# A change to a kernel

A Trainium2 kernel in raw Bass. Each change is traced through the code before it is run; then its result is given, and at the end why.

## The inputs

From the reference program:

~~~python
D_MODEL = 2048
BATCH = 1
SEQ = 256
DEPTH = 1
HEAD_DIM = 64
SWA_Q_HEADS = D_MODEL // (2 * HEAD_DIM)
SWA_KV_HEADS = max(1, SWA_Q_HEADS // 8)
SWA_GROUP = SWA_Q_HEADS // SWA_KV_HEADS
SWA_WINDOW = 128
SWA_BLOCK = 128
MOBA_HEADS = D_MODEL // (2 * HEAD_DIM)
MOBA_BLOCK = 256
MOBA_TOPK = 3
MOBA_Q_CHUNK = 32
N_HEADS = SWA_Q_HEADS + MOBA_HEADS
D_SWA = SWA_Q_HEADS * HEAD_DIM
D_SWA_KV = SWA_KV_HEADS * HEAD_DIM
D_MOBA = MOBA_HEADS * HEAD_DIM
D_MIX = D_SWA + D_MOBA
D_QKV = D_SWA + 2 * D_SWA_KV + 3 * D_MOBA
SPLIT_POINTS = [D_SWA, D_SWA + D_SWA_KV, D_SWA + 2 * D_SWA_KV,
                D_SWA + 2 * D_SWA_KV + D_MOBA, D_SWA + 2 * D_SWA_KV + 2 * D_MOBA]
REL_BUCKETS = 32
REL_MAX_DISTANCE = 2048
N_GROUPS = 4
EXPERTS_PER_GROUP = 8
N_EXPERTS = N_GROUPS * EXPERTS_PER_GROUP
D_EXPERT = 512
EXPERT_TOPK = 2
EPS = 1e-6
NEG = -1e30
SCALE = 1.0 / math.sqrt(HEAD_DIM)
kernel_name = 'hybrid_swa_sink_moba_hmoe_adaln'
_drawn_inputs = setup_inputs
def setup_inputs(seed: int = 0) -> dict:
    key = jax.random.key(seed)
    ks = jax.random.split(key, 20)
    def nrm(k, shape, scale):
        return jax.random.normal(k, shape, jnp.float32) * scale
    d = D_MODEL
    return {
        'x': nrm(ks[0], (BATCH, SEQ, d), 1.0),
        'c': nrm(ks[1], (BATCH, d), 1.0),
        'rel_bias': nrm(ks[2], (REL_BUCKETS, N_HEADS), 0.5),
        'w_ada': nrm(ks[3], (DEPTH, d, 6 * d), 0.5 * d ** -0.5),
        'b_ada': nrm(ks[4], (DEPTH, 6 * d), 0.1),
        'norm1_g': 1.0 + nrm(ks[5], (DEPTH, d), 0.02),
        'norm2_g': 1.0 + nrm(ks[6], (DEPTH, d), 0.02),
        'w_qkv': nrm(ks[7], (DEPTH, d, D_QKV), d ** -0.5),
        'attn_sinks': nrm(ks[8], (DEPTH, SWA_Q_HEADS), 0.5),
        'swa_out_g': 1.0 + nrm(ks[9], (DEPTH, D_SWA), 0.02),
        'moba_out_g': 1.0 + nrm(ks[10], (DEPTH, D_MOBA), 0.02),
        'w_o': nrm(ks[11], (DEPTH, D_MIX, d), D_MIX ** -0.5),
        'w_group': nrm(ks[12], (DEPTH, d, N_GROUPS), d ** -0.5),
        'b_group': nrm(ks[13], (DEPTH, N_GROUPS), 0.01),
        'w_expert_router': nrm(ks[14], (DEPTH, d, N_EXPERTS), d ** -0.5),
        'b_expert_router': nrm(ks[15], (DEPTH, N_EXPERTS), 0.01),
        'w_gate': nrm(ks[16], (DEPTH, N_EXPERTS, d, D_EXPERT), d ** -0.5),
        'w_up': nrm(ks[17], (DEPTH, N_EXPERTS, d, D_EXPERT), d ** -0.5),
        'w_down': nrm(ks[18], (DEPTH, N_EXPERTS, D_EXPERT, d), D_EXPERT ** -0.5),
        'final_g': 1.0 + nrm(ks[19], (d,), 0.02),
    }
def setup_inputs(seed=0):
    import zlib
    import numpy as np
    out = dict(_drawn_inputs(seed))
    spreads = {}
    factors = {'norm1_g': 6.597,
     'norm2_g': 4.979,
     'attn_sinks': 8.0,
     'swa_out_g': 8.0,
     'moba_out_g': 8.0,
     'b_group': 8.0,
     'b_expert_router': 27.238,
     'final_g': 8.372}
    for name, (base, spread) in spreads.items():
        noise = np.random.default_rng([zlib.crc32(name.encode()), seed]).standard_normal(out[name].shape)
        drawn = base * np.exp(spread * noise) if base else spread * noise
        out[name] = __import__('jax').numpy.asarray(drawn.astype(out[name].dtype))
    for name, factor in factors.items():
        out[name] = (out[name] * factor).astype(out[name].dtype)
    return out
~~~

## The kernel

This version passes the check below. Parts that the changes do not touch are left out, as marked.

~~~python
import math
from contextlib import ExitStack
import numpy as np
import concourse.bass as bass
from concourse import mybir
F32 = mybir.dt.float32
I32 = mybir.dt.int32
ALU = mybir.AluOpType
ACT = mybir.ActivationFunctionType
AX = mybir.AxisListType
P = 128
D = 2048
T = 256
H = T // P
KT = D // P
HD = 64
NHA, NHB = 16, 16
NH = NHA + NHB
KVA = 2
WINDOW = 128
BUCKETS = 32
MAX_DIST = 2048
G, EPG = 4, 8
E = G * EPG
FE = 512
NR = G + E
SLOTS = 64
EPS = 1e-6
NEG = -1e30
LOW = -3.0e38
SCALE = 1.0 / math.sqrt(HD)
RING = 8
SLOT = 4096
CW = 256
QKV_CHUNKS = (NHA * HD + 2 * KVA * HD + 3 * NHB * HD) // CW
WO_CHUNKS = D // CW
ADA_CHUNKS = KT // 2
SH1, SC1, G1, SH2, SC2, G2 = range(6)
UL = 384
EXP_CHUNKS = 6
def rel_bucket(dist):
    n = np.maximum(dist, 0)
    exact = BUCKETS // 2
    nf = np.maximum(n, 1).astype(np.float32)
    large = exact + (np.log(nf / np.float32(exact)) / np.float32(math.log(MAX_DIST / exact))
                     * np.float32(BUCKETS - exact)).astype(np.int32)
    return np.where(n < exact, n, np.minimum(large, BUCKETS - 1))
GROUP = ([(0, k) for k in range(4)] + [(1, k) for k in range(4)] + [(0, 4), (0, 5)] + [(2, k) for k in range(4)]
         + [(1, 4), (1, 5)] + [(3, k) for k in range(4)] + [(2, 4), (2, 5), (3, 4), (3, 5)])
GU_AT = [GROUP.index((i, 0)) for i in range(4)]
DN_AT = [GROUP.index((i, 4)) for i in range(4)]
GU_END = [k + 4 for k in GU_AT]
DN_END = [k + 2 for k in DN_AT]
C_ID, C_TRI, C_ONE = 0, P, 2 * P
C_IOTA = 3 * P
C_DG = C_IOTA + SLOTS
C_DE = C_DG + G
C_REV = C_DE + EPG
C_N = C_REV + P
def constants():
    c = np.zeros((P, C_N), np.float32)
    c[:, C_ID:C_ID + P] = np.eye(P)
    c[:, C_TRI:C_TRI + P] = np.triu(np.ones((P, P)), 1)
    c[:, C_ONE:C_ONE + P] = 1.0
    c[:, C_IOTA:C_IOTA + SLOTS] = np.arange(SLOTS)
    c[:, C_DG:C_DG + G] = np.arange(G, 0, -1)
    c[:, C_DE:C_DE + EPG] = np.arange(EPG, 0, -1)
    c[:, C_REV:C_REV + P] = np.eye(P)[::-1]
    dist = 255 - np.arange(UL)
    line = np.zeros((BUCKETS, 2 * UL), np.float32)
    line[rel_bucket(dist), np.arange(UL)] = (dist >= 0)
    bad = np.zeros((NH, UL), np.float32)
    bad[:NHA, (dist < 0) | (dist >= WINDOW)] = NEG
    bad[NHA:, dist < 0] = NEG
    line[:, UL:] = bad
    return c, line
def stream_plan():
    order = [("ada", (part, j), "pe") for part in (SH1, SC1) for j in range(ADA_CHUNKS)]
    vec = [("adv", (part, j), "dve") for part in (G1, SH2, SC2) for j in range(ADA_CHUNKS)]
    done = 0
    for c in range(QKV_CHUNKS):
        order.append(("qkv", c, "pe"))
        upto = min(len(vec), (c + 1) * len(vec) // (QKV_CHUNKS - 2))
        order += vec[done:upto]
        done = upto
    order += [("bias", 0, "bias"), ("bias", 1, "bias"), ("x", 0, "x")]
    for c in range(WO_CHUNKS):
        order += [("wo", c, "pe"), ("adv", (G2, c), "dve")]
    number = {(k, i): n for n, (k, i, _) in enumerate(order)}
    seen, free = {}, []
    for _, _, who in order:
        seen[who] = seen.get(who, 0) + 1
        free.append((who, seen[who]))
    return order, number, free
def layer_kernel(nc, x, c, rel_bias, w_ada, b_ada, norm1_g, norm2_g, w_qkv, attn_sinks, swa_out_g,
                 moba_out_g, w_o, w_group, b_group, w_router, b_router, w_gate, w_up, w_down,
                 final_g, cst_d, line_d, out):
    order, number, free_at = stream_plan()
    N0 = len(order)
    PE0 = sum(who == "pe" for _, _, who in order)
    assert N0 % 2 == 0
    S0 = N0 % RING
    x_v = x[0].rearrange("(h p) n -> p h n", p=P)
    out_v = out[0].rearrange("(h p) n -> p h n", p=P)
    ada_v = w_ada[0].rearrange("(p t) n -> p t n", t=KT)
    qkv_v = w_qkv[0].rearrange("(t p) n -> p t n", p=P)
    wo_v = w_o[0].rearrange("(t p) n -> p t n", p=P)
    gate_v = w_gate[0].rearrange("e (p t) n -> e p t n", t=KT)
    up_v = w_up[0].rearrange("e (p t) n -> e p t n", t=KT)
    down_v = w_down[0].rearrange("e (k p) n -> e p k n", p=P)
    u_scr = nc.dram_tensor("u_scr", [NH, UL], F32, kind="Internal").ap()
    m_scr = nc.dram_tensor("m_scr", [6, D], F32, kind="Internal").ap()
    with ExitStack() as ctx:
        def sb(name, n, dt=F32):
            return ctx.enter_context(nc.sbuf_tensor(name, [P, n], dt))
        def sem(name):
            return ctx.enter_context(nc.semaphore(name))
        ring = sb("ring", RING * SLOT)
        r1 = sb("r1", H * D)
        r2 = sb("r2", H * D)
        r3 = sb("r3", H * D)
        W = sb("W", 7424)
        cst = sb("cst", C_N)
        vrow = sb("vrow", P)
        gy = sb("gy", H * CW)
        idr = sb("idr", H * P)
        sq = sb("sq", 2 * T)
        sm = sb("sm", 640)
        ovi = sb("ovi", 1, I32)
        PS = ctx.enter_context(nc.psum_tensor("PS", [P, 8, 512], F32))
        def slot(s):
            return ring[:, s * SLOT:(s + 1) * SLOT]
        x1 = r1[:, :].rearrange("p (h n) -> p h n", h=H)
        qT = r1[:, :].rearrange("p (b t) -> p b t", t=T)
        hT = r2[:, :].rearrange("p (k t) -> p k t", t=T)
        yT = hT
        kTb = r3[:, :].rearrange("p (b t) -> p b t", t=T)
        h2T = kTb
        acc = r3[:, :].rearrange("p (h n) -> p h n", h=H)
        fgb = r2[:, 0:D]
        VW = (KVA + NHB) * HD
        v_sb = W[:, 0:H * VW].rearrange("p (h n) -> p h n", h=H)
        o = H * VW
        kTa = W[:, o:o + 2 * KVA * T].rearrange("p (b t) -> p b t", t=T)
        o += 2 * KVA * T
        L = W[:, o:o + 4 * 384].rearrange("p (b t) -> p b t", b=4)
        PT = W[:, o + 4 * 384:o + 8 * 384].rearrange("p (b t) -> p b t", b=4)
        ada_acc = W[:, o:o + D]
        mrow = W[:, o + D:o + D + 512]
        brow = W[:, o + D + 512:o + D + 1024]
        line = W[0:NH, o:o + 2 * UL]
        relb = W[0:BUCKETS, o + 2 * UL:o + 2 * UL + NH]
        u_sb = W[0:NH, o + 2 * UL + NH:o + 3 * UL + NH]
        g1b = W[:, 0:D]
        wr = W[:, o - 4 * T:o - 4 * T + KT * NR].rearrange("p (t n) -> p t n", n=NR)
        lgT = W[0:NR, o - 4 * T + KT * NR:o - 4 * T + KT * NR + T]
        RT0 = o
        yd = W[:, 0:D]
        EQ = W[:, 2048:2560].rearrange("p (h n) -> p h n", h=H)
        selr = W[:, 2560:3072].rearrange("p (h n) -> p h n", h=H)
        selg = W[:, 3072:3584].rearrange("p (h n) -> p h n", h=H)
        selT = W[:, 3584:3840]
        ex, den, rc, sg, hid = [W[:, 3840 + T * i:3840 + T * (i + 1)] for i in range(5)]
        hidT = W[:, 5120:5376].rearrange("p (b n) -> p b n", b=2)
        g2b = W[:, 5376:5376 + D]
        junk = W[:, 0:D]
        ident = cst[:, C_ID:C_ID + P]
        rev = cst[:, C_REV:C_REV + P]
        tri = cst[:, C_TRI:C_TRI + P]
        ones = cst[:, C_ONE:C_ONE + P]
        iota = cst[:, C_IOTA:C_IOTA + SLOTS]
        at = [0]
        def small(n):
            at[0] += n
            assert at[0] <= 640
            return sm[:, at[0] - n:at[0]]
        ssum, rstd = small(H), small(H)
        cT, cE = small(KT), small(KT)
        g1T, goT, g2T = small(KT), small(KT), small(KT)
        g1goT = sm[:, at[0] - 3 * KT:at[0] - KT]
        A1, B1, A2, B2 = small(KT), small(KT), small(KT), small(KT)
        sink = small(NHA)
        nmx, psum_, rden = (small(NH * 2).rearrange("p (h t) -> p h t", t=2) for _ in range(3))
        esink = small(NHA * 2).rearrange("p (h t) -> p h t", t=2)
        part = small(H * WO_CHUNKS).rearrange("p (h c) -> p h c", h=H)
        over = small(H * E).rearrange("p (h e) -> p h e", h=H)
        posx, gatex = (small(H * (E + 4)).rearrange("p (h e) -> p h e", h=H) for _ in range(2))
        posm, gates = posx[:, :, 0:E], gatex[:, :, 0:E]
        rb = W[:, RT0 - 4 * T + KT * NR + T:RT0 - 4 * T + KT * NR + T + NR]
        assert KT * NR + T + NR <= 4 * T
        rt_at = [RT0]
        def rt(*dims):
            n = int(np.prod(dims))
            v = W[:, rt_at[0]:rt_at[0] + n]
            rt_at[0] += n
            names = "abc"[:len(dims)]
            if len(dims) == 1:
                return v
            spec = "p (" + " ".join(names) + ") -> p " + " ".join(names)
            return v.rearrange(spec, **dict(zip(names, dims)))
        R_lg, R_goh, R_t4, R_ge, R_x = rt(H, NR), rt(H, G), rt(H, G), rt(H, G), rt(H, G, EPG)
        R_in, R_in2, R_o1, R_o2, R_t8 = (rt(H, EPG) for _ in range(5))
        R_gm, R_v1, R_v2, R_m, R_e2, R_w1 = (rt(H) for _ in range(6))
        R_mem = rt(H, E)
        F_h = slot(6).rearrange("p (k t) -> p k t", t=T)
# ... lines 206 to 232 left out
        ex_ok, silu_st, hid_ok, hd_ps, hidT_ok = sem("ex_ok"), sem("silu_st"), sem("hid_ok"), sem("hd_ps"), sem("hidT_ok")
        st_ps, selT_ok, yd_ok, sc_ps, acc_ok = sem("st_ps"), sem("selT_ok"), sem("yd_ok"), sem("sc_ps"), sem("acc_ok")
        fb_in, fb_up, fb_ex, fb_hid, fb_tps, fb_tok, fb_dn, fb_acc, fb_ht, fb_hps, fb_link = (
            [sem(f"fb{i}") for i in range(11)])
        fb_y = sem("fb_y")
        fg_in = sem("fg_in")
        fin_in, f_ss, f_ms, f_rt, f_r, o_ok, o_out = (sem("fin_in"), sem("f_ss"), sem("f_ms"), sem("f_rt"),
                                                    sem("f_r"), sem("o_ok"), sem("o_out"))
        v_ch, a_ch = sem("v_ch"), sem("a_ch")
        def on_ring(eng, kind, i):
            n = number[kind, i]
            eng.wait_ge(landed[n % RING], 16 * (n // RING + 1))
            return slot(n % RING)
        def chain(eng, s):
            n = [0]
            def link(ins):
                n[0] += 1
                ins.then_inc(s, 1)
                eng.wait_ge(s, n[0])
            return link
        MADE = [SH1, SC1, G1, SH2, SC2, G2]
        SUM_AFTER = {}
# ... lines 255 to 258 left out
        NQ = NHA * HD // CW
        BQ, BK, BV = NQ + 1, NQ + 1 + NHB * HD // CW, NQ + 1 + 2 * NHB * HD // CW
        CPB = CW // P
        block = ctx.enter_context(nc.Block())
        def quadrant_rows(pt_):
            return bass.AP(b_ada.tensor, b_ada.offset + pt_ * D, [[512, 4], [0, 32], [1, 512]])
# ... lines 265 to 275 left out
            def read_by(sp, who, count):
                s, each = {"pe": (pe_chunk, 1), "dve": (accd, 2), "bias": (lg_ok, NH // 2), "x": (xr_ok, 1)}[who]
                sp.wait_ge(s, each * count)
            def load(n, dst, src):
                if n >= RING:
                    who, count = free_at[n - RING]
                    read_by(sp, who, count)
                sp.dma_start(dst, src).then_inc(landed[n % RING], 16)
# ... lines 284 to 299 left out
            def expert_chunk(e, k, s):
                if k < 4:
                    v = (gate_v, up_v)[k % 2]
                    t0 = (k // 2) * (KT // 2)
                    return (slot(s).rearrange("p (t n) -> p t n", n=FE), v[e, :, t0:t0 + KT // 2, :])
                return (slot(s).rearrange("p (t n) -> p t n", n=D), down_v[e, :, 2 * (k - 4):2 * (k - 4) + 2, :])
# ... lines 306 to 333 left out
        def _(pool):
# ... lines 335 to 359 left out
            pool.wait_ge(rl_ps, 1)
            nc.gpsimd.tensor_copy(r3[:, :], r1[:, :]).then_inc(acc_ok, 1)
            pool.dma_start(g2b, bass.AP(m_scr.tensor, m_scr.offset + G2 * D, [[0, P], [1, D]])).then_inc(fin_in, 16)
            pool.wait_ge(pe_chunk, PE0 + 24 * (E // 4 - 1) + GU_END[3])
            pool.dma_start(fgb, bass.AP(final_g.tensor, final_g.offset, [[0, P], [1, D]])).then_inc(fg_in, 16)
        @block.scalar
        def _(act):
            A = nc.scalar
# ... lines 368 to 411 left out
            def exps(h):
                act.wait_ge(nm_ok, h + 1)
                A.activation(L[:, h % 4, 0:T], L[:, h % 4, 0:T], ACT.Exp, bias=nmx[:, h, 0:1],
                             accum_out=psum_[:, h, 0:1])
                last = A.activation(L[:, h % 4, T:384], L[:, h % 4, T:384], ACT.Exp, bias=nmx[:, h, 1:2],
                                    accum_out=psum_[:, h, 1:2])
                if h < NHA:
                    last = A.activation(esink[:, h, :], nmx[:, h, :], ACT.Exp, bias=sink[:, h:h + 1])
                last.then_inc(p_ok, 1)
            def pt_evac(h):
                act.wait_ge(pt_ps, h + 1)
                if h >= 4:
                    act.wait_ge(y_ps, (h - 4) // 2 + 1)
                A.activation(PT[:, h % 4, :], PS[:, 2 + h % 2, 0:384], ACT.Copy).then_inc(pt_ok, 1)
            def squares(b):
                act.wait_ge(y_ok, b + 1)
                if b >= 2:
                    act.wait_ge(yss_ps, b - 1)
                A.activation(sq[:, b % 2 * T:(b % 2 + 1) * T], yT[:, b, :], ACT.Square).then_inc(sq_ok, 1)
# ... lines 431 to 468 left out
            def hg_evac(g):
                for i in range(0, KT // 2, 2):
                    act.wait_ge(ga_ps, 8 * g + i + 1)
                    for t in (2 * i, 2 * i + 1):
                        last = A.activation(hT[:, t, :], PS[:, 2, t % 2 * T:(t % 2 + 1) * T], ACT.Identity,
                                            scale=A2[:, t:t + 1], bias=B2[:, t:t + 1])
                    last.then_inc(hg_act, 1)
            def selT_evac(p):
                act.wait_ge(st_ps, p + 1)
                A.activation(selT, PS[:, 2, 0:T], ACT.Copy).then_inc(selT_ok, 1)
            with act.Fori(0, E // 4) as g:
                hg_evac(g)
                def exp_gate(i):
                    act.wait_ge(pe_chunk, PE0 + 24 * g + GU_END[i])
                    if i:
                        act.wait_ge(hid_ok, 4 * g + i)
                    A.activation(ex, PS[:, i % 2, 0:T], ACT.Exp, scale=-1.0).then_inc(ex_ok, 1)
                def hidT_evac(i):
                    act.wait_ge(hd_ps, 4 * g + i + 1)
                    A.activation(hidT, PS[:, 3, 0:T].rearrange("p (b n) -> p b n", b=2), ACT.Copy).then_inc(hidT_ok, 1)
# ... lines 489 to 500 left out
            with act.If(n_over > 0):
                with act.Fori(0, E) as e:
                    for h in range(H):
# ... lines 504 to 506 left out
                        A.activation(F_hT, PS[:, 2, :], ACT.Copy).then_inc(fb_tok, 1)
                act.wait_ge(fb_acc, 8 * E)
            for h in range(H):
                for ch in range(4):
                    act.wait_ge(acc_ok, 8 * (E // 2 - 1) + 4 * h + ch + 2)
                    A.activation(F_ex, acc[:, h, 512 * ch:512 * ch + 512], ACT.Square,
                                 accum_out=part[:, h, ch:ch + 1]).then_inc(f_ms, 1)
                    act.wait_ge(f_ms, 4 * h + ch + 1)
                act.wait_ge(f_rt, h + 1)
                A.activation(rstd[:, h:h + 1], rstd[:, h:h + 1], ACT.Sqrt).then_inc(f_r, 1)
        @block.vector
        def _(dve):
            V = nc.vector
            link = chain(dve, v_ch)
            def mean_sq(dst, src, n):
                link(V.tensor_scalar(dst, src, 1.0 / n, EPS, ALU.mult, ALU.add))
# ... lines 523 to 533 left out
            for h in range(H):
                V.tensor_scalar(idr[:, h * P:(h + 1) * P], ident, rstd[:, h:h + 1], None, ALU.mult).then_inc(id_ok, 1)
            for i in range(1, KT // 2, 2):
                dve.wait_ge(tr_ps, i + 1)
                V.tensor_copy(hT[:, 2 * i:2 * i + 2, :], PS[:, i % 4, :].rearrange("p (k t) -> p k t", k=2)).then_inc(tr_dve, 1)
            def mod_row(i):
                dve.wait_ge(*((brow1_in, 32) if i < 2 else (brow_in, 16 * (i - 1))))
                if i > 2:
                    dve.wait_ge(mod_out, 16 * (i - 2))
                V.tensor_tensor(mrow, PS[:, 6, :], sq[:, :] if i == 1 else brow, ALU.add).then_inc(mod_ok, 1)
# ... lines 544 to 559 left out
            def ada_chunk(pt_, j):
                w = on_ring(dve, "adv", (pt_, j)).rearrange("p (t n) -> p t n", t=2)
                for r in range(2):
                    t = 2 * j + r
                    if t == 0:
                        if pt_ != G1:
                            dve.wait_ge(mod_ps, MADE.index(pt_) - 2)
                        ins = V.tensor_scalar(ada_acc, w[:, 0, :], cT[:, 0:1], None, ALU.mult)
                    else:
                        dve.wait_ge(accd, ada_n[0])
# ... lines 570 to 576 left out
                dve.wait_ge(mod_ps, i + 1)
                mod_row(2 + i)
            def logits(h):
                dve.wait_ge(s_ps, h + 1)
                if h % 16 == 0:
                    n = number["bias", h // 16]
                    dve.wait_ge(landed[n % RING], 16 * (n // RING + 1))
                if h >= 4:
                    dve.wait_ge(pt_ps, h - 3)
                B = slot(number["bias", h // 16] % RING).rearrange("p (h k) -> p h k", h=16)[:, h % 16, :]
                low = sink[:, h:h + 1] if h < NHA else LOW
                V.tensor_tensor_reduce(out=L[:, h % 4, 0:T], in0=PS[:, h % 2, 0:T], in1=B, scale=1.0, scalar=low,
                                       op0=ALU.add, op1=ALU.max, accum_out=nmx[:, h, 0:1])
                V.tensor_tensor_reduce(out=L[:, h % 4, T:384], in0=PS[:, h % 2, T:384], in1=B[:, P:T], scale=1.0,
                                       scalar=low, op0=ALU.add, op1=ALU.max, accum_out=nmx[:, h, 1:2]).then_inc(lg_ok, 1)
                dve.wait_ge(lg_ok, h + 1)
                V.tensor_scalar(nmx[:, h, :], nmx[:, h, :], -1.0, None, ALU.mult).then_inc(nm_ok, 1)
            def normalise(h):
                dve.wait_ge(p_ok, h + 1)
                if h < NHA:
                    link(V.tensor_tensor(psum_[:, h, :], psum_[:, h, :], esink[:, h, :], ALU.add))
                link(V.reciprocal(rden[:, h, :], psum_[:, h, :]))
                V.tensor_scalar(L[:, h % 4, 0:T], L[:, h % 4, 0:T], rden[:, h, 0:1], None, ALU.mult)
                V.tensor_scalar(L[:, h % 4, T:384], L[:, h % 4, T:384], rden[:, h, 1:2], None, ALU.mult).then_inc(pn_ok, 1)
            def y_evac(b):
                dve.wait_ge(y_ps, b + 1)
                V.tensor_copy(yT[:, b, :], PS[:, 4 + b % 2, 0:T]).then_inc(y_ok, 1)
            dve.wait_ge(small_in, 32)
            for h in range(NH + 4):
                if h < NH:
                    logits(h)
                if 1 <= h <= NH:
                    normalise(h - 1)
                if h >= 5 and h % 2 == 1:
                    y_evac((h - 5) // 2)
            dve.wait_ge(yss_ps, NH // 2)
            for i in range(2):
                ins = V.tensor_scalar(sq[:, i * T:(i + 1) * T], PS[:, 6 + i, 0:T], 1.0 / (NHA * HD), EPS, ALU.mult, ALU.add)
            ins.then_inc(yms_ok, 1)
            dve.wait_ge(yrt_ok, 1)
            link(V.reciprocal(sq[:, :], sq[:, :]))
            dve.wait_ge(y_ok, NH // 2)
            for b in range(KT):
                i = b // (KT // 2)
                V.scalar_tensor_tensor(yT[:, b, :], yT[:, b, :], goT[:, b:b + 1], sq[:, i * T:(i + 1) * T],
                                       ALU.mult, ALU.mult).then_inc(yn_ok, 1)
            gyv = gy[:, :].rearrange("p (h n) -> p h n", h=H)
            for cc in range(WO_CHUNKS):
                dve.wait_ge(pe_chunk, 2 * ADA_CHUNKS + QKV_CHUNKS + cc + 1)
                if cc == 0:
                    dve.wait_ge(xr_ok, 1)
                    dve.wait_ge(mod_in, 16 * 3)
                cols = slice(cc * CW, (cc + 1) * CW)
                gb = g1b[:, cols].unsqueeze(1).to_broadcast([P, H, CW])
                link(V.tensor_tensor(gyv, PS[:, cc % 4, :].rearrange("p (h n) -> p h n", h=H), gb, ALU.mult))
                ins = V.tensor_tensor(x1[:, :, cols], x1[:, :, cols], gyv, ALU.add)
                ins.then_inc(x1_ok, 1)
                ada_chunk(G2, cc)
            dve.wait_ge(x1_ss, WO_CHUNKS)
            link(V.reduce_sum(ssum, part, axis=AX.X))
            V.tensor_scalar(rstd, ssum, 1.0 / D, EPS, ALU.mult, ALU.add).then_inc(ms_ok, 1)
            dve.wait_ge(rt_ok, 2)
            link(V.reciprocal(rstd, rstd))
            for h in range(H):
                V.tensor_scalar(idr[:, h * P:(h + 1) * P], ident, rstd[:, h:h + 1], None, ALU.mult).then_inc(id_ok, 1)
            dve.wait_ge(mod_in, 16 * 3)
            V.scalar_tensor_tensor(A2, A2, 1.0, g2T, ALU.add, ALU.mult).then_inc(ab_ok, 1)
            dve.wait_ge(ab_ok, 2)
            for i in range(1, KT // 2, 2):
                dve.wait_ge(tr_ps, KT // 2 + i + 1)
                for t in (2 * i, 2 * i + 1):
                    last = V.tensor_scalar(h2T[:, t, :], PS[:, i % 4, t % 2 * T:(t % 2 + 1) * T], A2[:, t:t + 1],
                                           B2[:, t:t + 1], ALU.mult, ALU.add)
                last.then_inc(tr_dve, 1)
            dve.wait_ge(mod_ps, 4)
            mod_row(5)
            link(V.memset(posx[:, :, E:E + 4], -1.0))
            link(V.memset(gatex[:, :, E:E + 4], 0.0))
            dve.wait_ge(rw_in, 64)
            dve.wait_ge(rt_ps, 1)
            dve.wait_ge(mod_out, 16 * 4)
            link(V.tensor_tensor(R_lg, PS[:, 5, 0:H * NR].rearrange("p (h n) -> p h n", h=H),
                                 rb.unsqueeze(1).to_broadcast([P, H, NR]), ALU.add))
            def first_largest(dst, val, desc, n, top, tmp):
                link(V.reduce_max(top, val, axis=AX.X))
                link(V.tensor_tensor(tmp, val, top.unsqueeze(2).to_broadcast([P, H, n]), ALU.is_equal))
                link(V.tensor_tensor(tmp, tmp, desc.unsqueeze(1).to_broadcast([P, H, n]), ALU.mult))
                link(V.reduce_max(R_m, tmp, axis=AX.X))
                link(V.tensor_tensor(dst, tmp, R_m.unsqueeze(2).to_broadcast([P, H, n]), ALU.is_equal))
            grp = R_lg[:, :, 0:G]
            first_largest(R_goh, grp, cst[:, C_DG:C_DG + G], G, R_gm, R_t4)
            V.tensor_tensor(R_ge, grp, R_gm.unsqueeze(2).to_broadcast([P, H, G]), ALU.subtract).then_inc(ge_in, 1)
            for h in range(H):
                link(V.tensor_tensor(R_x[:, h], R_lg[:, h, G:NR].rearrange("p (g e) -> p g e", g=G),
                                     R_goh[:, h].unsqueeze(2).to_broadcast([P, G, EPG]), ALU.mult))
                link(V.reduce_sum(R_in[:, h], R_x[:, h].rearrange("p g e -> p e g"), axis=AX.X))
            desc = cst[:, C_DE:C_DE + EPG]
            first_largest(R_o1, R_in, desc, EPG, R_v1, R_t8)
            link(V.scalar_tensor_tensor(R_in2, R_o1, LOW, R_in, ALU.mult, ALU.add))
            first_largest(R_o2, R_in2, desc, EPG, R_v2, R_t8)
            V.tensor_tensor(R_e2, R_v2, R_v1, ALU.subtract).then_inc(e2_in, 1)
            link(V.tensor_tensor(R_t8, R_o1, R_o2, ALU.add))
            def by_group(dst, val):
                for h in range(H):
                    ins = V.tensor_tensor(dst[:, h].rearrange("p (g e) -> p g e", g=G),
                                          R_goh[:, h].unsqueeze(2).to_broadcast([P, G, EPG]),
                                          val[:, h].unsqueeze(1).to_broadcast([P, G, EPG]), ALU.mult)
                return ins
            by_group(R_mem, R_t8).then_inc(mem_ok, 1)
            dve.wait_ge(ge_ok, 1)
            link(V.reduce_sum(R_gm, R_ge, axis=AX.X))
            link(V.reciprocal(R_gm, R_gm))
            dve.wait_ge(e2_ok, 1)
            link(V.tensor_scalar_add(R_w1, R_e2, 1.0))
            link(V.reciprocal(R_w1, R_w1))
            link(V.tensor_tensor(R_w1, R_w1, R_gm, ALU.mult))
            link(V.tensor_tensor(R_e2, R_e2, R_w1, ALU.mult))
            link(V.tensor_tensor(R_o1, R_o1, R_w1.unsqueeze(2).to_broadcast([P, H, EPG]), ALU.mult))
            link(V.tensor_tensor(R_o2, R_o2, R_e2.unsqueeze(2).to_broadcast([P, H, EPG]), ALU.mult))
            link(V.tensor_tensor(R_o1, R_o1, R_o2, ALU.add))
            link(by_group(gates, R_o1))
            dve.wait_ge(pos_ps, 1)
            link(V.scalar_tensor_tensor(posm, PS[:, 7, 0:H * E].rearrange("p (h e) -> p h e", h=H), 1.0, R_mem,
                                        ALU.add, ALU.mult))
            link(V.tensor_scalar(posm, posm, -1.0, None, ALU.add))
            link(V.scalar_tensor_tensor(over, posm, float(SLOTS), gates, ALU.is_ge, ALU.mult))
            link(V.reduce_max(R_m[:, 0:1], PS[:, 7, H * E:(H + 1) * E], axis=AX.X))
            link(V.tensor_scalar(R_m[:, 1:2], R_m[:, 0:1], float(SLOTS), None, ALU.is_gt))
            V.tensor_copy(ovi[:, :], R_m[:, 1:2]).then_inc(routed, 1)
            dve.wait_ge(routed, 1)
            def build_sel(g):
                shape = [P, 4, SLOTS]
                for h in range(H):
                    pos4 = posx[:, h, bass.ds(4 * g, 4)].unsqueeze(2).to_broadcast(shape)
                    V.tensor_tensor(EQ[:, h].rearrange("p (e s) -> p e s", e=4), pos4,
                                    iota.unsqueeze(1).to_broadcast(shape), ALU.is_equal).then_inc(eq_ok, 1)
                dve.wait_ge(eq_ok, 2 * g + 2)
                for h in range(H):
                    gt4 = gatex[:, h, bass.ds(4 * g, 4)].unsqueeze(2).to_broadcast(shape)
                    V.tensor_scalar(selr[:, h], EQ[:, h], rstd[:, h:h + 1], None, ALU.mult).then_inc(sel_ok, 1)
                    V.tensor_tensor(selg[:, h].rearrange("p (e s) -> p e s", e=4),
                                    EQ[:, h].rearrange("p (e s) -> p e s", e=4), gt4, ALU.mult).then_inc(sel_ok, 1)
            def acc_add(p):
                for k in range(2 * 4):
                    h, ch = k // 4, k % 4
                    dve.wait_ge(sc_ps, 8 * p + k + 1)
                    a = acc[:, h, 512 * ch:512 * ch + 512]
                    V.tensor_tensor(a, a, PS[:, 6 + k % 2, :], ALU.add).then_inc(acc_ok, 1)
            def silu_up(g, i):
                dve.wait_ge(ex_ok, 4 * g + i + 1)
                V.tensor_scalar_add(den, ex, 1.0).then_inc(silu_st, 1)
                dve.wait_ge(silu_st, 12 * g + 3 * i + 1)
                V.reciprocal(rc, den).then_inc(silu_st, 1)
                dve.wait_ge(silu_st, 12 * g + 3 * i + 2)
                V.tensor_tensor(sg, rc, PS[:, i % 2, 0:T], ALU.mult).then_inc(silu_st, 1)
                dve.wait_ge(silu_st, 12 * g + 3 * i + 3)
                if i:
                    dve.wait_ge(hd_ps, 4 * g + i)
                V.tensor_tensor(hid, sg, PS[:, i % 2, T:2 * T], ALU.mult).then_inc(hid_ok, 1)
            def result(g, i):
                dve.wait_ge(pe_chunk, PE0 + 24 * g + DN_END[i])
                ydv = yd.rearrange("p (i q n) -> p i q n", i=2, q=2)
                g2v = g2b.rearrange("p (i q n) -> p i q n", i=2, q=2)
                for q in range(2):
                    rows = slice(64 * q, 64 * q + 64)
                    V.tensor_tensor(ydv[64 * (i % 2):64 * (i % 2) + 64, :, q, :], PS[rows, 4:6, :],
                                    g2v[rows, :, q, :], ALU.mult).then_inc(yd_ok, 1)
            build_sel(0)
            dve.wait_ge(fin_in, 16)
            dve.wait_ge(acc_ok, 1)
            with dve.Fori(0, E // 4) as g:
                for i in range(1, KT // 2, 2):
                    dve.wait_ge(ga_ps, 8 * g + i + 1)
                    for t in (2 * i, 2 * i + 1):
                        last = V.tensor_scalar(hT[:, t, :], PS[:, 3, t % 2 * T:(t % 2 + 1) * T], A2[:, t:t + 1],
                                               B2[:, t:t + 1], ALU.mult, ALU.add)
                    last.then_inc(hg_dve, 1)
                silu_up(g, 0)
                silu_up(g, 1)
                result(g, 0)
                silu_up(g, 2)
                result(g, 1)
                acc_add(2 * g)
                silu_up(g, 3)
                result(g, 2)
                dve.wait_ge(st_ps, 2 * g + 2)
                build_sel(g + 1)
                result(g, 3)
                acc_add(2 * g + 1)
            n_over = dve.value_load(ovi[0:1, 0:1], min_val=0, max_val=1)
            with dve.If(n_over > 0):
                for i in range(KT // 2):
                    dve.wait_ge(fb_hps, i + 1)
                    for r in range(2):
                        t = 2 * i + r
                        V.tensor_scalar(F_h[:, t, :], PS[:, 3 + i % 2, r * T:(r + 1) * T], A2[:, t:t + 1],
                                        B2[:, t:t + 1], ALU.mult, ALU.add).then_inc(fb_ht, 1)
                with dve.Fori(0, E) as e:
                    for h in range(H):
                        dve.wait_ge(fb_ex, 2 * e + h + 1)
                        V.tensor_scalar_add(F_ex, F_ex, 1.0).then_inc(fb_link, 1)
                        dve.wait_ge(fb_link, 6 * e + 3 * h + 1)
                        V.reciprocal(F_ex, F_ex).then_inc(fb_link, 1)
                        dve.wait_ge(fb_link, 6 * e + 3 * h + 2)
                        V.tensor_tensor(F_ex, F_ex, PS[:, 0, :], ALU.mult).then_inc(fb_link, 1)
                        dve.wait_ge(fb_link, 6 * e + 3 * h + 3)
                        V.tensor_tensor(F_hid, F_ex, PS[:, 1, :], ALU.mult).then_inc(fb_hid, 1)
                        for ch in range(4):
                            dve.wait_ge(fb_dn, 8 * e + 4 * h + ch + 2)
                            a = acc[:, h, 512 * ch:512 * ch + 512]
                            V.tensor_tensor(F_y, PS[:, 3 + ch, :], g2b[:, 512 * ch:512 * ch + 512],
                                            ALU.mult).then_inc(fb_y, 1)
                            dve.wait_ge(fb_y, 8 * e + 4 * h + ch + 1)
                            V.scalar_tensor_tensor(a, F_y, over[:, h, bass.ds(e, 1)], a,
                                                   ALU.mult, ALU.add).then_inc(fb_acc, 1)
                dve.wait_ge(fb_acc, 8 * E)
            dve.wait_ge(fg_in, 16)
            for h in range(H):
                dve.wait_ge(f_ms, 4 * h + 4)
                link(V.reduce_sum(ssum[:, h:h + 1], part[:, h, 0:4], axis=AX.X))
                V.tensor_scalar(rstd[:, h:h + 1], ssum[:, h:h + 1], 1.0 / D, EPS, ALU.mult, ALU.add).then_inc(f_rt, 1)
                dve.wait_ge(f_r, h + 1)
                link(V.reciprocal(rstd[:, h:h + 1], rstd[:, h:h + 1]))
                for n0 in (0, D // 2):
                    a = acc[:, h, n0:n0 + D // 2]
                    V.scalar_tensor_tensor(a, a, rstd[:, h:h + 1], fgb[:, n0:n0 + D // 2], ALU.mult, ALU.mult).then_inc(o_ok, 1)
        @block.tensor
        def _(pe):
            mm = nc.tensor.matmul
            pe.wait_ge(line_in, 32)
            mm(PS[0:NH, 7, 0:UL], relb, line[:, 0:UL], start=True, stop=True).then_inc(u_ps, 1)
            def transposes(rows, done_act, done_dve):
                for i in range(KT // 2):
                    if i >= 4:
                        pe.wait_ge(tr_act, done_act(i - 4))
                        if done_dve(i - 4):
                            pe.wait_ge(tr_dve, done_dve(i - 4))
                    for r in range(2):
                        for h in range(H):
                            last = mm(PS[:, i % 4, r * T + h * P:r * T + (h + 1) * P],
                                      rows(h, 2 * i + r), idr[:, h * P:(h + 1) * P],
                                      start=True, stop=True)
                    last.then_inc(tr_ps, 1)
            pe.wait_ge(vrow_in, 48)
            pe.wait_ge(cst_in, 16)
            mm(PS[:, 5, 0:2 * KT], vrow[0:2 * KT, :], ident[0:2 * KT, 0:2 * KT], start=True, stop=True).then_inc(vec_ps, 1)
            pe.wait_ge(id_ok, H)
            pe.wait_ge(x_in, 16)
            transposes(lambda h, t: x1[:, h, t * P:(t + 1) * P], lambda i: (i + 2) // 2, lambda i: (i + 1) // 2)
            pe.wait_ge(silu_c, 1)
            with pe.Fori(0, 2) as i:
                for j in range(ADA_CHUNKS):
                    pe.wait_ge(landed[j], 16 * i + 16)
                    w = slot(j).rearrange("p (t n) -> p t n", t=2)
                    for r in range(2):
                        for q in range(4):
                            last = mm(PS[32 * q:32 * q + 32, 6, :], cT[:, 2 * j + r:2 * j + r + 1].to_broadcast([P, 32]),
                                      w[:, r, 512 * q:512 * q + 512], start=(j + r == 0), stop=(j + r == ADA_CHUNKS))
                    last.then_inc(pe_chunk, 1)
                pe.wait_ge(mod_ok, i + 1)
                for j in range(4):
                    last = nc.tensor.transpose(PS[:, 7, j * P:(j + 1) * P], mrow[:, j * P:(j + 1) * P], ident)
                last.then_inc(mc_ps, 1)
            def sum_part(i):
                pe.wait_ge(accd, 2 * ADA_CHUNKS * (i + 1))
                pe.wait_ge(mod_ok, 2 + i)
                for q in range(4):
                    last = mm(PS[32 * q:32 * q + 32, 6, :], ones[:, 0:32], ada_acc[:, 512 * q:512 * q + 512],
                              start=True, stop=True)
                last.then_inc(mod_ps, 1)
            n_sum = 0
            for cc in range(QKV_CHUNKS):
                w = on_ring(pe, "qkv", cc).rearrange("p (t n) -> p t n", t=KT)
                if cc >= 4:
                    pe.wait_ge(qkv_ok, cc - 3)
                ps = PS[:, cc % 4, :]
                for sub in range(2):
                    if cc < BV and not (cc == NQ and sub == 1):
                        for t in range(KT):
                            if cc == 0 and sub == 0:
                                pe.wait_ge((aff_act, aff_dve)[t % 2], t // 2 + 1)
                            last = mm(ps[:, sub * T:(sub + 1) * T], w[:, t, sub * P:(sub + 1) * P], hT[:, t, :],
                                      start=(t == 0), stop=(t == KT - 1))
                    elif cc == NQ:
                        for h in range(H):
                            for t in range(KT):
                                last = mm(ps[:, T + h * P:T + (h + 1) * P], hT[:, t, h * P:(h + 1) * P], w[:, t, P:2 * P],
                                          start=(t == 0), stop=(t == KT - 1))
                    else:
                        for t in range(KT):
                            last = mm(ps[:, sub * CW:(sub + 1) * CW], hT[:, t, sub * P:(sub + 1) * P], w[:, t, :],
                                      start=(t == 0), stop=(t == KT - 1))
                last.then_inc(pe_chunk, 1)
                for _ in SUM_AFTER.get(cc, ()):
                    sum_part(n_sum)
                    n_sum += 1
            pe.wait_ge(qkv_ok, QKV_CHUNKS)
            def scores(h):
                if h >= 2:
                    pe.wait_ge(lg_ok, h - 1)
                k = kTa[:, 2 * (h // (NHA // KVA)) + h % 2, :] if h < NHA else kTb[:, h - NHA, :]
                mm(PS[:, h % 2, 0:T], qT[:, h // 2, P:T], k, start=True, stop=True)
                mm(PS[:, h % 2, T:384], qT[:, h // 2, 0:P], k[:, 0:P], start=True, stop=True).then_inc(s_ps, 1)
            def transpose_p(h):
                pe.wait_ge(pn_ok, h + 1)
                if h >= 2:
                    pe.wait_ge(pt_ok, h - 1)
                for k in range(3):
                    last = nc.tensor.transpose(PS[:, 2 + h % 2, k * P:(k + 1) * P], L[:, h % 4, k * P:(k + 1) * P], rev)
                last.then_inc(pt_ps, 1)
            def values(b):
                pe.wait_ge(pt_ok, 2 * b + 2)
                if b >= 2:
                    pe.wait_ge(y_ok, b - 1)
                for (q0, pk, half, st, sp_) in ((P, 0, 0, True, False), (P, 1, 1, False, True), (0, 2, 0, True, True)):
                    for r in range(2):
                        h = 2 * b + r
                        n0 = (h // (NHA // KVA)) * HD if h < NHA else KVA * HD + (h - NHA) * HD
                        last = mm(PS[64 * r:64 * r + 64, 4 + b % 2, q0:q0 + P], v_sb[:, half, n0:n0 + HD],
                                  PT[:, h % 4, pk * P:(pk + 1) * P], start=st, stop=sp_)
                last.then_inc(y_ps, 1)
            def square_sums(b):
                pe.wait_ge(sq_ok, b + 1)
                i, n = divmod(b, KT // 2)
                mm(PS[:, 6 + i, 0:T], ones, sq[:, b % 2 * T:(b % 2 + 1) * T], start=(n == 0),
                   stop=(n == KT // 2 - 1)).then_inc(yss_ps, 1)
            pe.wait_ge(mod_ok, 5)
            for h in range(NH + 5):
                if h < NH:
                    scores(h)
                if 2 <= h < NH + 2:
                    transpose_p(h - 2)
                if 4 <= h < NH + 4 and h % 2 == 0:
                    values((h - 4) // 2)
                if h >= 6 and h % 2 == 0:
                    square_sums((h - 6) // 2)
            for cc in range(WO_CHUNKS):
                w = on_ring(pe, "wo", cc).rearrange("p (t n) -> p t n", t=KT)
                if cc >= 4:
                    pe.wait_ge(x1_ok, cc - 3)
                for h in range(H):
# ... lines 918 to 943 left out
            def chunk_at(g, m):
                s = (S0 + m) % RING
                pe.wait_ge(landed[s], 16 * (N0 // RING + 1 + (S0 + m) // RING) + 48 * g)
                return s
            def scatter(p):
                pe.wait_ge(selT_ok, p + 1)
                pe.wait_ge(yd_ok, 4 * p + 4)
                for k in range(8):
                    h, ch = k // 4, k % 4
                    pe.wait_ge(acc_ok, 8 * p + max(1, k))
                    mm(PS[:, 6 + k % 2, :], selT[:, h * P:(h + 1) * P], yd[:, 512 * ch:512 * ch + 512],
                       start=True, stop=True).then_inc(sc_ps, 1)
            def sel_transpose(p, pi):
                for h in range(H):
                    last = nc.tensor.transpose(PS[:, 2, h * P:(h + 1) * P], selg[:, h, pi * P:(pi + 1) * P], ident)
                last.then_inc(st_ps, 1)
            with pe.Fori(0, E // 4) as g:
# ... lines 961 to 971 left out
                def gate_up(i):
                    for half in range(2):
                        s = chunk_at(g, GU_AT[i] + 2 * half)
                        chunk_at(g, GU_AT[i] + 2 * half + 1)
                        w = ring[:, s * SLOT:(s + 2) * SLOT].rearrange("p (m t n) -> p m t n", m=2, n=FE)
                        for t in range(KT // 2):
                            k = half * (KT // 2) + t
                            for j in range(2):
                                last = mm(PS[64 * j:64 * j + 64, i % 2, :].rearrange("p (m n) -> p m n", m=2),
                                          hT[:, k, i * SLOTS:(i + 1) * SLOTS], w[:, :, t, 256 * j:256 * j + 256],
                                          start=(k == 0), stop=(k == KT - 1))
                        last.then_inc(pe_chunk, 2)
                def hid_transpose(i):
                    pe.wait_ge(hid_ok, 4 * g + i + 1)
                    for b in range(2):
                        last = nc.tensor.transpose(PS[:, 3, b * P:(b + 1) * P], hid[:, b * P:(b + 1) * P], ident)
                    last.then_inc(hd_ps, 1)
                def down(i):
# ... lines 990 to 992 left out
                    for j in range(2):
                        w = slot(chunk_at(g, DN_AT[i] + j)).rearrange("p (b n) -> p b n", b=2)
                        for b in range(2):
                            for i2 in range(2):
                                for q in range(2):
                                    ch = 2 * i2 + q
                                    last = mm(PS[64 * q:64 * q + 64, 4 + i2, :], hidT[:, b, 64 * j:64 * j + 64],
                                              w[:, b, 512 * ch:512 * ch + 512], start=(j + b == 0), stop=(j + b == 2))
                        last.then_inc(pe_chunk, 1)
                gate_up(0)
# ... lines 1003 to 1018 left out
            with pe.If(n_over > 0):
                pe.wait_ge(acc_ok, 8 * E // 2 + 1)
                for i in range(KT // 2):
                    if i >= 2:
# ... lines 1023 to 1030 left out
                with pe.Fori(0, E) as e:
                    pe.wait_ge(fb_in, 96 * e + 96)
                    for h in range(H):
# ... lines 1034 to 1043 left out
                        pe.wait_ge(fb_tok, 2 * e + h + 1)
                        for ch in range(4):
                            for k in range(4):
                                w = slot(4 + k // 2).rearrange("p (b n) -> p b n", b=2)
                                last = mm(PS[:, 3 + ch, :], F_hT[:, k * P:(k + 1) * P],
                                          w[:, k % 2, 512 * ch:512 * ch + 512], start=(k == 0), stop=(k == 3))
                            last.then_inc(fb_dn, 1)
                        pe.wait_ge(fb_acc, 8 * e + 4 * h + 4)
_INS = ['x', 'c', 'rel_bias', 'w_ada', 'b_ada', 'norm1_g', 'norm2_g', 'w_qkv', 'attn_sinks', 'swa_out_g',
        'moba_out_g', 'w_o', 'w_group', 'b_group', 'w_expert_router', 'b_expert_router', 'w_gate', 'w_up',
        'w_down', 'final_g']
def kernel(**inputs):
# ... lines 1056 to 1065 left out
    for name, a in arrays.items():
        args.append(nc.dram_tensor(name, a.shape, _mybir.dt.from_np(a.dtype), kind="ExternalInput").ap())
    shape = arrays["in_x"].shape
    args.append(nc.dram_tensor("out_0", shape, _mybir.dt.float32, kind="ExternalOutput").ap())
# ... lines 1070 to 1073 left out
~~~

## The check

Each version is built for the chip and then run in the instruction-level simulator with its race detector on. The run must end, and the outputs must be finite and agree with the reference within bounds. A version can fail by a data race, a semaphore race, a deadlock, NaN or inf, wrong values, a read of memory that it has not written, or a refusal by the build. The simulator fills memory that was never written with NaN and refuses most reads of bytes that still belong to an earlier tile.

## Change 1, to the kernel above

~~~diff
--- before.py
+++ after.py
@@ -62,7 +62,7 @@
     c[:, C_ID:C_ID + P] = np.eye(P)
     c[:, C_TRI:C_TRI + P] = np.triu(np.ones((P, P)), 1)
     c[:, C_ONE:C_ONE + P] = 1.0
-    c[:, C_IOTA:C_IOTA + SLOTS] = np.arange(SLOTS)
+    c[:, C_IOTA:C_IOTA + SLOTS] = np.where(np.arange(SLOTS) < 20, np.arange(SLOTS), -7)
     c[:, C_DG:C_DG + G] = np.arange(G, 0, -1)
     c[:, C_DE:C_DE + EPG] = np.arange(EPG, 0, -1)
     c[:, C_REV:C_REV + P] = np.eye(P)[::-1]
@@ -699,9 +699,9 @@
             link(V.scalar_tensor_tensor(posm, PS[:, 7, 0:H * E].rearrange("p (h e) -> p h e", h=H), 1.0, R_mem,
                                         ALU.add, ALU.mult))
             link(V.tensor_scalar(posm, posm, -1.0, None, ALU.add))
-            link(V.scalar_tensor_tensor(over, posm, float(SLOTS), gates, ALU.is_ge, ALU.mult))
+            link(V.scalar_tensor_tensor(over, posm, 20.0, gates, ALU.is_ge, ALU.mult))
             link(V.reduce_max(R_m[:, 0:1], PS[:, 7, H * E:(H + 1) * E], axis=AX.X))
-            link(V.tensor_scalar(R_m[:, 1:2], R_m[:, 0:1], float(SLOTS), None, ALU.is_gt))
+            link(V.tensor_scalar(R_m[:, 1:2], R_m[:, 0:1], 20.0, None, ALU.is_gt))
             V.tensor_copy(ovi[:, :], R_m[:, 1:2]).then_inc(routed, 1)
             dve.wait_ge(routed, 1)
             def build_sel(g):
@@ -735,6 +735,8 @@
                 V.tensor_tensor(hid, sg, PS[:, i % 2, T:2 * T], ALU.mult).then_inc(hid_ok, 1)
             def result(g, i):
                 dve.wait_ge(pe_chunk, PE0 + 24 * g + DN_END[i])
+                if i == 0:
+                    dve.wait_ge(fin_in, 16)
                 ydv = yd.rearrange("p (i q n) -> p i q n", i=2, q=2)
                 g2v = g2b.rearrange("p (i q n) -> p i q n", i=2, q=2)
                 for q in range(2):
@@ -742,8 +744,6 @@
                     V.tensor_tensor(ydv[64 * (i % 2):64 * (i % 2) + 64, :, q, :], PS[rows, 4:6, :],
                                     g2v[rows, :, q, :], ALU.mult).then_inc(yd_ok, 1)
             build_sel(0)
-            dve.wait_ge(fin_in, 16)
-            dve.wait_ge(acc_ok, 1)
             with dve.Fori(0, E // 4) as g:
                 for i in range(1, KT // 2, 2):
                     dve.wait_ge(ga_ps, 8 * g + i + 1)
@@ -789,6 +789,7 @@
                             dve.wait_ge(fb_y, 8 * e + 4 * h + ch + 1)
                             V.scalar_tensor_tensor(a, F_y, over[:, h, bass.ds(e, 1)], a,
                                                    ALU.mult, ALU.add).then_inc(fb_acc, 1)
+                            dve.wait_ge(fb_acc, 8 * e + 4 * h + ch + 1)
                 dve.wait_ge(fb_acc, 8 * E)
             dve.wait_ge(fg_in, 16)
             for h in range(H):
~~~

### Trace

1. The hunks, in order.
 - `constants`: iota columns 20..63 become -7; columns 0..19 are unchanged.
 - Router: the thresholds of `over` and of `R_m[:, 1:2]` go from 64 to 20.
 - `result`: gains `dve.wait_ge(fin_in, 16)` for i == 0.
 - Before the expert loop: the waits on `fin_in` 16 and `acc_ok` 1 are removed.
 - Fallback: `dve.wait_ge(fb_acc, 8 * e + 4 * h + ch + 1)` follows the update of `a`.

2. Does -7 match any position? `posm` is (count+1)*member-1, so it is -1 for a non-member and 0 or more for a member. The pads are `memset(posx[:, :, E:E + 4], -1.0)`. Nothing equals -7, so slots 20..63 have all-zero selection columns. Their gathered input is 0 and their `hT` is B2, written and finite. Their `selg` entries are 0, so they scatter nothing.

3. Is any token lost or counted twice? Position 19 matches iota 19, and `over` is 0 since 19 >= 20 is false. Position 20 matches no slot, and `over` holds its gate. A count of 20 has last position 19, and is_gt 20 is false. A count of 21 gives position 20 and a true flag. The split and the branch flag agree.

4. Is the fallback entered? There are 256 tokens with two experts each: 512 assignments over 32 experts, mean 16. `norm2_g` is scaled by about 5, so token-dependent logits outweigh biases of about 0.08 and 0.27. Some expert above 20 is nearly certain, and the fallback will run. Everything in it now matters.

5. The `fin_in` move. Pool's DMA writes `g2b`, W[5376:7424]. Between the old and new wait points DVE writes `hT` (r2), `den`, `rc`, `sg` and `hid`; the last ends at 3840+5*256 = 5120. EQ, `selr` and `selg` end at 3584. None overlaps `g2b`. The first reader is `result(g, 0)`, now behind the wait. On trips g = 1..7 the value 16 is already met. `result(g, 1)` to `result(g, 3)` follow it on DVE.

6. The removed `acc_ok` wait. Pool writes r3 with `tensor_copy(r3[:, :], r1[:, :]).then_inc(acc_ok, 1)`. Can DVE's first `acc_add(0)` read r3 early? It waits `sc_ps` 1, which PE raises after `pe.wait_ge(acc_ok, 8 * p + max(1, k))`, that is 1. No DVE increment precedes that, so only Pool's can meet it. For p=0, k=1 the wait is 1; for k=2 it is 2, met by DVE's k=0 add. For p=15, k=7 it is 127. The total is 1+16*8 = 129. Neither a data race nor a semaphore race comes of the removal.

7. The added `fb_acc` wait. At e=0,h=0,ch=0 it asks 1, just incremented. At e=0,h=1,ch=0 it asks 5, the fifth increment. At e=31,h=1,ch=3 it asks 256, the last. It waits only on DVE's preceding instruction, so it cannot block for ever once that instruction issues. It also retires the read of `F_y` before the next write.

8. Do the other fallback counts close? `fb_link` takes three increments per (e,h), matching 6e+3h. `fb_y` has one per ch, matching. `fb_dn` is asked for `8 * e + 4 * h + ch + 2`, while the printed PE loop gives one per ch: 4 after ch=3 of the first half, against a wait of 5. PE then waits `fb_acc` 4, which would lock. At the last trip the wait is 257 against 256 printed increments. A single earlier increment would make every count exact, as `acc_ok` has from Pool's copy. Lines 1023 to 1030, which run once before the expert loop, are left out, as is much of SP's code, so the presence of that increment is undecided here.

9. Fallback data. `x1` in r1 is not overwritten in the printed lines. Banks 3 to 6 are written by PE per ch and read after `fb_dn`. PE's next half starts after `fb_acc` 8e+4h+4, so the same banks are free and the next expert's update of `a` follows the old one. `rstd` is rewritten only after the If. The final ACT squares stand behind `fb_acc` 8E. The placement of `F_ex`, `F_y` and `F_hT` is left out.

10. Weighing. The capacity split is exact, and both moved waits are covered. The riskiest new access is DVE's first read of `acc`, closed by PE's `pe.wait_ge(acc_ok, 8 * p + max(1, k))`. The residual risk is the newly run fallback, above all a deadlock on `fb_dn` if no base increment stands in the omitted lines. The uniform +2 fits a deliberate base count, so a pass is the likelier forecast.

Verdict before the run: it passes the check (chance of passing: 66 in 100).

### Result

The version passed the check.

## Why change 1 passed

A near version failed with a data race:

~~~text
RaceCondition: Single-core race (core 0)
WRITE(ring) without proper synchronization with prior op READ(ring) which is DVE instruction #936, but this WRITE is only synchronized with DVE instructions through #935.
Prior Instruction I-2336 : DVE TensorScalarPtr out=[dt.float32@r3_set:[[4096, 128], [1, 512]]] in=[dt.float32@ring_set+30208:[[32768, 128], [1, 512]], dt.float32@sm_set:R[DVE_tmp_2341][[640, 128], [1, 1]], dt.float32@r3_set:[[4096, 128], [1, 512]]] op0=AluOpType.mult reverse0=False op1=AluOpType.add reverse1=False apply_transpose=False is_tensor_scalar_addr=False is_scalar_tensor_tensor=True is_tensor_tensor_scan=False negate_second_output=False  update:S[fb7]++1
[cut]
~~~

From that version to this one:

~~~diff
--- before.py
+++ after.py
@@ -736,4 +736,6 @@
             def result(g, i):
                 dve.wait_ge(pe_chunk, PE0 + 24 * g + DN_END[i])
+                if i == 0:
+                    dve.wait_ge(fin_in, 16)
                 ydv = yd.rearrange("p (i q n) -> p i q n", i=2, q=2)
                 g2v = g2b.rearrange("p (i q n) -> p i q n", i=2, q=2)
@@ -743,6 +745,4 @@
                                     g2v[rows, :, q, :], ALU.mult).then_inc(yd_ok, 1)
             build_sel(0)
-            dve.wait_ge(fin_in, 16)
-            dve.wait_ge(acc_ok, 1)
             with dve.Fori(0, E // 4) as g:
                 for i in range(1, KT // 2, 2):
@@ -790,4 +790,5 @@
                             V.scalar_tensor_tensor(a, F_y, over[:, h, bass.ds(e, 1)], a,
                                                    ALU.mult, ALU.add).then_inc(fb_acc, 1)
+                            dve.wait_ge(fb_acc, 8 * e + 4 * h + ch + 1)
                 dve.wait_ge(fb_acc, 8 * E)
             dve.wait_ge(fg_in, 16)
~~~

The easiest place to break is the reuse of `F_y` inside the fallback. DVE writes it from `PS[:, 3 + ch, :]`, waits on `fb_y`, and then `V.scalar_tensor_tensor(a, F_y, ...)` reads it. The next trip writes `F_y` again. Here `dve.wait_ge(fb_acc, 8 * e + 4 * h + ch + 1)` covers that read first.

In the near version `fb_y` covered only the writer of `F_y`. The message names the reader, DVE #936: it reads `ring_set+30208`, writes `r3_set` at offset 0 (h=0, ch=0) and updates `fb7`, which is `fb_acc`. The racing WRITE was ordered only through #935, likely the `F_y` write that `fb_y` covers. The message does not name that WRITE; it is likely the next trip's `tensor_tensor` into `F_y`.

The rule comes from the message: issue order on DVE does not order a rewrite after a read, so a wait or an explicit drain must cover the reader. Harm on a chip is not run. The Vector page measures stale same-engine reads after writes, not this order.

The removed `acc_ok` wait is replaced by a chain: DVE waits on `sc_ps`, which PE raises only after `pe.wait_ge(acc_ok, 8 * p + max(1, k))`. The moved `fin_in` wait still precedes the first read of `g2b`.

The trace in hindsight. The forecast was right. Step 7 decided it: the new wait "also retires the read of `F_y` before the next write". Step 6 closed the removed `acc_ok` wait.

Step 8 is false in "which run once before the expert loop": the left-out lines open with the body of `if i >= 2:` inside `for i in range(KT // 2)`, which runs for i = 2 to 7, six times. Step 10 is false in "both moved waits": one wait moved and `acc_ok` was removed. It also ranked `acc` riskiest, though the near run broke at `F_y`.

Step 4 estimated that the fallback runs; the near message's `fb7` update shows it does. Step 8's `fb_dn` base increment rested on left-out lines. Since this version ended, that doubt is settled in the simulator; where the increment stands is not printed. Step 9 left the placement of `F_y` open; the message puts it in `ring`.

To carry over. When a scratch buffer is rewritten on each trip of a loop on one engine, check that a wait or an explicit drain covers the last reader of the previous trip, not only its writer. When a direct wait is removed, find the other engine's wait that still carries the order.
